# A change to a kernel

A Trainium2 kernel in raw Bass. Each change is traced through the code before it is run; then its result is given, and at the end why.

## The inputs

From the reference program:

~~~python
D_MODEL = 1024
BATCH = 1
SEQ = 1024
DEPTH = 1
N_HEADS_A = 8
N_KV_HEADS_A = 2
HEAD_DIM_A = 64
GROUP_A = N_HEADS_A // N_KV_HEADS_A
N_IDX_HEADS = 4
IDX_DIM = 64
TOPK_MAX = 256
N_HEADS_B = 8
Q_LORA = 384
KV_LORA = 256
NOPE_DIM = 64
ROPE_DIM = 32
V_DIM_B = 64
ROPE_THETA = 10000.0
D_FF = 4 * D_MODEL
PLE_DIM = 256
Q_BLOCK = 128
EPS = 1e-6
IN_SIZES = (
    N_HEADS_A * HEAD_DIM_A,
    N_KV_HEADS_A * HEAD_DIM_A,
    N_KV_HEADS_A * HEAD_DIM_A,
    N_IDX_HEADS * IDX_DIM,
    IDX_DIM,
    N_IDX_HEADS,
    Q_LORA,
    KV_LORA,
    ROPE_DIM,
    D_MODEL,
    D_MODEL,
)
D_IN = sum(IN_SIZES)
kernel_name = "hybrid_dsa_mla_gated_block"
_drawn_inputs = setup_inputs
def setup_inputs(seed: int = 0) -> dict:
    key = jax.random.key(seed)
    ks = jax.random.split(key, 20)
    x = jax.random.normal(ks[0], (BATCH, SEQ, D_MODEL), jnp.float32)
    p = jax.random.normal(ks[1], (DEPTH, BATCH, SEQ, PLE_DIM), jnp.float32)
    offsets = jax.random.randint(ks[2], (BATCH, 1), 0, 4096, dtype=jnp.int32)
    positions = (jnp.arange(SEQ, dtype=jnp.int32)[None, :] + offsets).astype(jnp.int32)
    L = DEPTH
    return {
        "x": x,
        "p": p,
        "positions": positions,
        "g_mix": _gain(ks[3], (L, D_MODEL)),
        "w_in": _dense(ks[4], (L, D_MODEL, D_IN), D_MODEL),
        "g_cq": _gain(ks[5], (L, Q_LORA)),
        "w_uq": _dense(ks[6], (L, Q_LORA, N_HEADS_B * (NOPE_DIM + ROPE_DIM)), Q_LORA),
        "g_ckv": _gain(ks[7], (L, KV_LORA)),
        "w_ukv": _dense(ks[8], (L, KV_LORA, N_HEADS_B * (NOPE_DIM + V_DIM_B)), KV_LORA),
        "w_pa": _dense(ks[9], (L, N_HEADS_A * HEAD_DIM_A, D_MODEL), N_HEADS_A * HEAD_DIM_A),
        "w_pb": _dense(ks[10], (L, N_HEADS_B * V_DIM_B, D_MODEL), N_HEADS_B * V_DIM_B),
        "w_out": _dense(ks[11], (L, D_MODEL, D_MODEL), D_MODEL),
        "g_mlp": _gain(ks[12], (L, D_MODEL)),
        "w_ff1": _dense(ks[13], (L, D_MODEL, D_FF), D_MODEL),
        "w_ff2": _dense(ks[14], (L, D_FF, D_MODEL), D_FF),
        "g_ple": _gain(ks[15], (L, D_MODEL)),
        "w_ple_gate": _dense(ks[16], (L, D_MODEL, D_MODEL), D_MODEL),
        "w_ple": _dense(ks[17], (L, PLE_DIM, D_MODEL), PLE_DIM),
        "g_final": _gain(ks[18], (D_MODEL,)),
    }
def setup_inputs(seed=0):
    import zlib
    import numpy as np
    out = dict(_drawn_inputs(seed))
    spreads = {}
    factors = {'g_cq': 8.0, 'g_ckv': 8.0, 'g_mlp': 3.407, 'g_ple': 8.0, 'g_final': 2.895}
    for name, (base, spread) in spreads.items():
        noise = np.random.default_rng([zlib.crc32(name.encode()), seed]).standard_normal(out[name].shape)
        drawn = base * np.exp(spread * noise) if base else spread * noise
        out[name] = __import__('jax').numpy.asarray(drawn.astype(out[name].dtype))
    for name, factor in factors.items():
        out[name] = (out[name] * factor).astype(out[name].dtype)
    return out
~~~

## The kernel

This version passes the check below. Parts that the changes do not touch are left out, as marked.

~~~python
import itertools
from contextlib import ExitStack
import concourse.bass as bass
from concourse import mybir
P = 128
F32 = mybir.dt.float32
F32R = mybir.dt.float32r
BF16 = mybir.dt.bfloat16
I32 = mybir.dt.int32
ALU = mybir.AluOpType
ACT = mybir.ActivationFunctionType
AXIS = mybir.AxisListType
# ... lines 13 to 28 left out
KT, WCOL = 4, 256
# ... lines 30 to 60 left out
def build(nc, x, p, positions, g_mix, w_in, g_cq, w_uq, g_ckv, w_ukv, w_pa, w_pb, w_out, g_mlp, w_ff1, w_ff2,
          g_ple, w_ple_gate, w_ple, g_final, out):
    _, S, D = x.shape
    FF = w_ff1.shape[2]
    QL, KVL, PL = w_uq.shape[1], w_ukv.shape[1], w_ple.shape[1]
    TT = S // P
    DT = D // P
    QT, KVT = QL // P, KVL // P
    HALF = S // 2
# ... lines 70 to 77 left out
    assert (S, D) == (1024, 1024) and QT == 3 and KVT == 2
    GATES_N = 2 * D // (2 * WCOL)
    OUT_N = D // (2 * WCOL)
    CHUNK = 4
    FFN = FF // (CHUNK * P)
# ... lines 83 to 85 left out
    x2, p2, out2 = x[0], p[0, 0], out[0]
    wi, uq, ukv, pa, pb, wo = w_in[0], w_uq[0], w_ukv[0], w_pa[0], w_pb[0], w_out[0]
    f1, f2, pg, pw = w_ff1[0], w_ff2[0], w_ple_gate[0], w_ple[0]
    gates_d = nc.dram_tensor("gates_scratch", (2 * D // P, P, S), F32, kind="Internal").ap()
    rope_d = nc.dram_tensor("rope_scratch", (2, P, S), F32, kind="Internal").ap()
    h_d = nc.dram_tensor("h_scratch", (D // P, P, S), F32, kind="Internal").ap()
# ... lines 92 to 94 left out
    with ctx:
# ... lines 96 to 100 left out
        MISC = 198 * K
# ... lines 102 to 112 left out
        x_tok = at("x_tok", R1, [TT, D])
# ... lines 114 to 128 left out
        gmix_row = at("gmix_row", R2, [D])
        merged_lo = at("merged_lo", R2, [DT, S], F32R)
        gated = at("gated", R2 + 32 * K, [2, S])
        p_tok = at("p_tok", R2 + 20 * K, [TT, PL])
# ... lines 133 to 135 left out
        b_hi = [at(f"b_hi{j}", o * K, [7, HALF], F32R) for j, o in enumerate((56, 104, 24, 40))]
        b_lo = [at(f"b_lo{j}", o * K, [7, HALF], F32R) for j, o in enumerate((70, 118, 136, 152))]
# ... lines 138 to 143 left out
        u_one = at("u_one", 16 * K, [HALF])
        u_two = [at(f"u_two{j}", o * K, [HALF]) for j, o in enumerate((18, 172))]
# ... lines 146 to 177 left out
        rms = at("rms", MISC, [S])
# ... lines 179 to 181 left out
        gfin_row = at("gfin_row", MISC + 4 * K, [D])
# ... lines 183 to 196 left out
        eps_c = col("eps")
# ... lines 198 to 216 left out
        ps = ctx.enter_context(nc.psum_tensor("ps", [P, 8, HALF], F32))
        def bank(b, n=1):
            return ps[:, b:b + n, :].rearrange("p b n -> p (b n)")
# ... lines 220 to 298 left out
        sq_summed = sem("sq_summed")
        root_done = sem("root_done")
# ... lines 301 to 305 left out
        h_in = [sem(f"h_in{q}") for q in range(2 * OUT_N)]
# ... lines 307 to 323 left out
        hid_in = [sem(f"hid_in{k}") for k in range(CHUNK)]
        hid_hi_done = sem("hid_hi_done")
        hid_lo_done = sem("hid_lo_done")
        p_loaded = sem("p_loaded")
# ... lines 328 to 352 left out
        FIN_GROUP = OUT_GROUP + 2 * OUT_N + 1 + 4 * FFN + 4 * OUT_N
        FF2_SLAB, PLE_SLAB = 55, 55 + 4 * FFN
        SQ3 = 2 * OUT_N + 1
# ... lines 356 to 359 left out
        IDX_UNITS = [(i, pair, c, min(HALF, KEYS[i] - c)) for i in range(SELECT_FROM, TT)
                     for pair in range(IDX_HEADS // 2) for c in range(0, KEYS[i], HALF)]
# ... lines 362 to 407 left out
        SLOPES = [2.0 ** (-8.0 * (hd + 1) / HEADS) for hd in range(HEADS)]
# ... lines 409 to 419 left out
        BANK_BLOCKS = HALF // P
# ... lines 421 to 453 left out
        def pieces_of(n):
            br, i, _ = STEPS[n]
            return 1 if br == "A" else -(-KEYS[i] // HALF)
# ... lines 457 to 473 left out
        def _(sp):
# ... lines 475 to 566 left out
            sp.wait_ge(pv_done, NB)
            load_gates(0)
            with sp.Fori(0, DT // 2 - 1) as i:
                at_.loop(i, 2, 0)
                load(wt(pb, 0, KT, (i + 1) * WCOL, WCOL))
                load(wt(pa, 0, KT, (i + 1) * WCOL, WCOL))
                sp.wait_ge(gated_ready, i + 1)
                load_gates(i + 1)
                at_.end(DT // 2 - 1)
            for q in range(2 * OUT_N):
                load_kn(wo, q * WCOL)
                if q < 2:
                    sp.wait_ge(gated_ready, DT // 2)
                else:
                    freed(sp, (OUT_GROUP + q - 2) % 2, free_count(OUT_GROUP + q - 2))
                sp.dma_start(xs[:, q % 2, :, :], x2.rearrange("(t q) d -> q t d", q=P)
                             [:, :, q * WCOL:(q + 1) * WCOL]).then_inc(xs_loaded[q % 2], 16)
            def load_unit(u):
                for par in range(2):
                    sp.dma_start(f_raw[u % 2][:, par, :, :],
                                 f1.rearrange("(k a q) c -> a q k c", a=2, q=P)[par][:, :, u * WCOL:(u + 1) * WCOL]
                                 ).then_inc(f_in[u % 2], 16)
            def store_unit(u):
                sp.wait_ge(hid_sq, 2 * (u + 1))
                for c in range(2):
                    sp.dma_start(hid_d[2 * u + c], c_out[u % 2][c][:, :]).then_inc(hid_stored[u % 2], 16)
            def load_hid(i, k):
                sp.dma_start(hid_lo[i % 2][k][:, :].bitcast(F32), hid_d[CHUNK * i + k]).then_inc(hid_in[k], 16)
            def load_ff2(n):
                i, j = n // 4, n % 4
                load(f2[i * (CHUNK * P):(i + 1) * (CHUNK * P), j * WCOL:(j + 1) * WCOL].rearrange("(k q) c -> q k c", q=P))
            sp.wait_ge(lo_ready, at_.slabs)
            load_unit(0)
            freed(sp, OUT_GROUP % 2, free_count(OUT_GROUP + 2))
            load_unit(1)
            for u in range(2, UNITS_1 + 1):
                sp.wait_ge(a_lo_done, POS[u - 2, "P4"] + 1)
                wait_sum(sp, u - 2, 4)
                if u < UNITS_1:
                    load_unit(u)
                else:
                    load_ff2(0)
                    load_ff2(1)
                if u >= 3:
                    store_unit(u - 3)
            sp.wait_ge(a_used, POS[UNITS_1 - 1, "P2"] + 1)
            for b in range(2):
                sp.wait_ge(hid_stored[b], 32)
            for k in range(CHUNK - 1):
                load_hid(0, k)
# ... lines 617 to 622 stand in the diff
            for b in range(2):
                sp.wait_ge(hid_stored[b], 32 * (UNITS_1 // 2))
# ... lines 625 to 636 stand in the diff
                        load_hid(n // 4 + 1, k)
                load_ff2(n)
            for q in range(2 * OUT_N):
                load_kn(pg, q * WCOL)
                load(wt(pw, 0, 2, q * WCOL, WCOL), 2)
            sp.wait_ge(sq_summed, 2)
            sp.dma_start(gfin_row[:, :], g_final.partition_broadcast(P)).then_inc(gfin_loaded, 16)
            for t in range(TT):
                sp.wait_ge(fin_out, t + 1)
                sp.dma_start(out2[t * P:(t + 1) * P, :], fin_stage(t)).then_inc(stored[t % 4], 16)
            for b in range(4):
                sp.wait_ge(stored[b], 16 * TT // 4)
        @block.gpsimd
        def _(pool):
            at_ = Place()
            with nc.allow_non_contiguous_dma(reason="gain and position columns, one float per partition"):
                for c, g in ((g_cq_c, g_cq[0]), (g_ckv_c, g_ckv[0]), (g_mlp_c, g_mlp[0]), (g_ple_c, g_ple[0])):
                    pool.dma_start(c, g.rearrange("(k q) -> q k", q=P)).then_inc(const_cols, 16)
                pool.dma_start(pos_ci[:, :], positions[0].rearrange("(t q) -> q t", q=P)).then_inc(const_cols, 16)
            pool.memset(ident[:, :], 0.0).then_inc(consts_half, 1)
            pool.memset(ones[:, :], 1.0).then_inc(consts_ready, 1)
            pool.wait_ge(consts_half, 1)
            pool.affine_select(out=ident[:, :], in_=ident[:, :], compare_op=ALU.not_equal, fill=1.0, base=0,
                               pattern=[[-1, P]], channel_multiplier=1).then_inc(consts_ready, 1)
            def lo_parts(k):
                for _ in range(k):
                    s, first, num, _ = at_.slab()
                    pool.wait_ge(hi_ready, num + 1)
                    pool.tensor_tensor(lo_of(first)[:, :, :], w_raw[s][:, :, :], hi_of(first)[:, :, :].bitcast(F32),
                                       ALU.subtract).then_inc(lo_ready, 1)
            lo_parts(2)
            pool.wait_ge(near_dist, SELECT_FROM)
            for i in range(SELECT_FROM):
                diag = sc[:, SC_AT[i] + i * P:SC_AT[i] + KEYS[i]]
                pool.affine_select(out=diag, in_=diag, compare_op=ALU.is_ge, fill=-NEG, base=0,
                                   pattern=[[-1, P]], channel_multiplier=1).then_inc(near_masked, 1)
            lo_parts(4)
            for i in range(SELECT_FROM, TT):
                diag = sc[:, SC_AT[i] + i * P:SC_AT[i] + KEYS[i]]
                pool.wait_ge(rel_used, IDX_HEADS * (i - SELECT_FROM + 1))
                pool.affine_select(out=diag, in_=diag, compare_op=ALU.is_ge, fill=LOWEST, base=0,
                                   pattern=[[-1, P]], channel_multiplier=1).then_inc(far_masked, 1)
                if i == TT - 2:
                    lo_parts(1)
            lo_parts(7)
            def latent_lo(c):
                full, dst_lo, dst_hi, total, first, before = LATENTS[c][0:6]
                pool.wait_ge(c_hi, c + 1)
                pool.tensor_tensor(dst_lo, full, dst_hi.bitcast(F32), ALU.subtract).then_inc(c_lo, 1)
                if not first:
                    pool.wait_ge(c_sq, c + 1)
                    if before >= 1:
# ... lines 689 to 716 left out
            lo_loop(OUT_N, 4)
# ... lines 718 to 736 left out
            for trips, n in ((FFN, 4), (OUT_N, 6)):
                lo_loop(trips, n)
        @block.scalar
        def _(act):
# ... lines 741 to 764 left out
            for t in range(TT):
# ... lines 766 to 773 left out
                act.activation(rstd_c[:, t % 2:t % 2 + 1], ss_c[:, t % 2:t % 2 + 1], ACT.Sqrt,
                               bias=eps_c, scale=1.0 / D).then_inc(row_std, 1)
# ... lines 776 to 785 left out
            link(act.activation(stage[lo:hi, :], stage[lo:hi, :], ACT.Sin, scale=inv_c[lo:hi, 1:2]))
# ... lines 787 to 807 left out
            for g in range(2):
# ... lines 809 to 811 left out
                for j in range(2):
                    last = act.activation(qa[:, 2 * g + j, :], tile_ps(half, j), ACT.Copy,
                                          scale=q_scale[:, 2 * g + j:2 * g + j + 1])
# ... lines 815 to 821 left out
            def latent(c, src, last):
# ... lines 823 to 830 left out
                ins = act.activation(full, src, ACT.Copy, scale=gain)
# ... lines 832 to 878 left out
            for part in range(2):
# ... lines 880 to 885 left out
                if part == 0:
                    half = group()
                    act.activation(rms_c[:, 0, :], tile_ps(half, 0), ACT.Sqrt, bias=eps_c, scale=1.0 / QL)
                    act.activation(rms_c[:, 1, :], tile_ps(half, 1), ACT.Sqrt, bias=eps_c, scale=1.0 / KVL).then_inc(
                        psum_free[half], 1)
            half = group()
            act.activation(q_norm, tile_ps(half, 0)[:, 0:TT], ACT.Copy, scale=1.0 / SCALE_B)
# ... lines 893 to 907 left out
            for g in range(2):
                half = group(2 * g)
                for j in range(4):
                    t = 4 * g + j
                    last = act.activation(vb[:, t, :], bank(4 * half + j), ACT.Copy, scale=kv_norm[:, t:t + 1])
# ... lines 913 to 925 left out
            def copy_inv(br):
                for half in range(2):
                    u = UNIT_AT["inv", br, half]
                    copy_unit(u, inv_t[0:2 * HEADS, half * HALF:(half + 1) * HALF], bank(u % RING)[0:2 * HEADS, :])
# ... lines 930 to 934 left out
            for n in range(N + 3):
                if n >= 3:
                    take_y(n - 3)
                for e in range(2):
                    if 1 <= n <= N:
                        copy_turned(n - 1, e)
                    if n < N:
# ... lines 942 to 945 left out
                        act.activation(prob, prob, ACT.Exp, bias=shift_c[:, m % 4:m % 4 + 1],
                                       scale=q_norm[:, i:i + 1] if br == "B" else SLOPES[hd],
# ... lines 948 to 966 left out
            def norm_hi_part(gain, k):
                act.activation(n2_hi[:, bass.ds(k, 1), :].rearrange("q a n -> q (a n)"),
                               h[:, bass.ds(k, 1), :].rearrange("q a n -> q (a n)"), ACT.Copy,
                               scale=gain[:, bass.ds(k, 1)]).then_inc(norm_hi, 1)
# ... lines 971 to 975 left out
            for q in range(2 * OUT_N):
                if q < 2 * OUT_N - 1:
# ... lines 978 to 981 left out
                for c in range(2):
                    if c == 1:
                        act.wait_ge(h_copied, 2 * q + 1)
                    act.activation(n_pair[:, c, :], tile_ps(half, c), ACT.Copy,
                                   scale=g_mlp_c[:, 2 * q + c:2 * q + c + 1]).then_inc(n_done, 1)
                def take_squares():
                    act.wait_ge(h_copied, 2 * (q + 1))
                    act.wait_ge(sq_pair, q)
                    act.activation(gated[:, :, :], hp[:, :, :], ACT.Square).then_inc(h_sq, 1)
                    act.dma_start(h_d[2 * q:2 * q + 2].rearrange("a q n -> q a n"), hp[:, :, :]).then_inc(h_spilled, 16)
                if q < 2 * OUT_N - 1:
                    take_squares()
                if q == 2 * OUT_N - 2:
                    act.wait_ge(slab_used, at_.slabs + 1)
                act.wait_ge(n_done, 2 * (q + 1))
                act.activation(b_hi[q][:, B11, :], n_pair[:, 0, 0:HALF], ACT.Copy).then_inc(b_hi_done, 1)
                act.activation(b_hi[q][:, B21:B22 + 1, :].rearrange("q a n -> q (a n)"), n_pair[:, 1, :],
                               ACT.Copy).then_inc(b_hi_done, 1)
                for j, (t, at0) in enumerate(((t12, T1), (t34, T3))):
                    act.wait_ge(t_ready, 4 * q + (3 if j == 0 else 4))
                    act.activation(b_hi[q][:, at0:at0 + 2, :].rearrange("q a n -> q (a n)"), t[:, :],
                                   ACT.Copy).then_inc(b_hi_done, 1)
                    if q == 2 * OUT_N - 1 and j == 0:
                        first_hi(4)
                        first_hi(5)
                if q == 2 * OUT_N - 2:
                    for o in range(4):
                        first_hi(o)
            take_squares()
            def copy_chain(u, name):
                act.wait_ge(a_used, POS[u, name] + 1)
                if name == "P6":
                    if u >= 2:
                        act.wait_ge(c12_done, u - 1)
                    dst = u_two[u % 2]
                else:
                    if name == "P1":
                        before = (c11_done, u) if u < 2 else (c22_done, u)
                    else:
                        before = ((c11_done, 2), (c22_done, 1))[u] if u < 2 else (c11_done, u + 1)
                    if before[1] > 0:
                        act.wait_ge(*before)
                    dst = u_one
                act.activation(dst[:, :], unit_bank(u, 0), ACT.Copy).then_inc(u_copied, 1)
            def hid_square(u, c):
                for t in ("11", "12") if c == 0 else ("21", "22"):
                    act.wait_ge(relu_done, RELU_AT[u, t])
                act.activation(c_out[u % 2][c][:, :], c_out[u % 2][c][:, :], ACT.Square).then_inc(hid_sq, 1)
            def hid_high(i, k):
                act.wait_ge(hid_in[k], 16 * (i + 1))
                act.activation(hid_hi[i % 2][k][:, :], hid_lo[i % 2][k][:, :].bitcast(F32), ACT.Copy).then_inc(hid_hi_done, 1)
            HI_AT = {0: (6,), 4: (7, 8), 5: (9, 10), 6: (11,), 7: (12, 13)}
            for o, (u, name) in enumerate(PRODUCTS):
                if name in ("P1", "P6", "P7"):
# ... lines 1036 to 1041 stand in the diff
                            act.wait_ge(sq_ready, SQ3)
# ... lines 1043 to 1053 stand in the diff
                    hid_square(PRODUCTS[o - 1][0], 0)
                if o == POS[UNITS_1 - 2, "P3"]:
                    hi_parts(1)
                if o == POS[UNITS_1 - 1, "P6"]:
                    hi_parts(1)
                if o == POS[UNITS_1 - 1, "P5"]:
                    for k in range(CHUNK - 1):
                        hid_high(0, k)
                if o == POS[UNITS_1 - 1, "P4"]:
                    hid_high(0, CHUNK - 1)
            hid_square(UNITS_1 - 1, 1)
            hid_square(UNITS_1 - 1, 0)
            def root():
                hi_parts(1)
                act.wait_ge(sq_summed, 2)
                act.activation(rms[:, :], tile_ps((at_.groups + 1) % 2, 0), ACT.Sqrt, bias=eps_c,
                               scale=1.0 / D).then_inc(root_done, 1)
                hi_parts(1)
            for i in range(FFN):
                for q in range(4):
                    hi_parts(1)
                    half, done, _, free = at_.group(1)
                    if i < FFN - 1:
                        complete(act, done)
                        hid_high(i + 1, q)
                        continue
                    freed(act, half, free)
                    for k in (2 * q, 2 * q + 1):
                        if k >= 2:
                            act.wait_ge(sq_ready, SQ3 + k - 1)
# ... lines 1084 to 1090 stand in the diff
            root()
            for q in range(2 * OUT_N):
                if q:
                    hi_parts(2 if q < 3 else 1)
                half, _, _, free = at_.group(2)
                act.wait_ge(gate_in, q + 1)
                freed(act, half, free)
                act.activation(tmp[:, q % 2, :, :], tmp[:, q % 2, :, :], ACT.Sigmoid).then_inc(gate_fn, 1)
                at_.group(1)
                if q < 3:
                    hi_parts(1)
            act.activation(fin_c[:, 0:1], eps_c, ACT.Sqrt).then_inc(fin_ss, 1)
            for t in range(TT):
                group()
                act.activation(squares[:, t % 2, :], fin_bank(t), ACT.Square,
                               accum_out=ss_c[:, t % 2:t % 2 + 1]).then_inc(fin_ss, 1)
                act.wait_ge(fin_ss, t + 2)
                act.activation(fin_c[:, t % 4:t % 4 + 1], ss_c[:, t % 2:t % 2 + 1], ACT.Sqrt,
                               bias=eps_c, scale=1.0 / D).then_inc(fin_std, 1)
        @block.vector
        def _(dve):
            at_ = Place()
            steps = [0]
            def link(ins):
                steps[0] += 1
                ins.then_inc(dve_step, 1)
                dve.wait_ge(dve_step, steps[0])
            def group(slabs=0, turn=False):
                half, done, _, free = at_.group(slabs, turn)
                complete(dve, done)
                return half
            dve.memset(eps_c, EPS).then_inc(row_ready, 1)
            link(dve.memset(rows[0:1, :, :], 0.0))
            half_rope = ROPE // 2
            for j in range(half_rope):
                dve.memset(rows[0:1, 0, j:P:half_rope], THETA ** (-j / half_rope))
            signs = rows[0:1, 1, :].rearrange("q (g h j) -> q g h j", h=2, j=half_rope)
            dve.memset(signs[:, :, 0, :], -1.0)
            dve.memset(signs[:, :, 1, :], 1.0).then_inc(row_ready, 1)
            for t in range(YT):
                for j in range(2):
                    dve.memset(q_scale[j * HEAD_DIM:(j + 1) * HEAD_DIM, t:t + 1], SCALE_A / SLOPES[2 * t + j])
            def x_lo(t):
                half, _, _, _ = at_.group()
                dve.wait_ge(n_hi_done, t + 1)
                dve.tensor_tensor(n_lo[:, :, t * P:(t + 1) * P],
                                  bank(4 * half, 2).rearrange("q (k n) -> q k n", k=DT),
                                  n_hi[:, :, t * P:(t + 1) * P].bitcast(F32), ALU.subtract).then_inc(psum_free[half], 1)
            dve.wait_ge(gains_loaded, 16)
            dve.wait_ge(col_done, 1)
# ... lines 1141 to 1274 left out
            def scale_y(br, p):
                dve.wait_ge(y_copied, y_steps(br, p))
                for half in range(2):
                    u = UNIT_AT["spread", br, p, half]
                    dve.wait_ge(turned, u + 1)
                    y = y_of(br)[:, p, half * HALF:(half + 1) * HALF]
# ... lines 1281 to 1343 left out
            def inverse(n):
                dve.wait_ge(root_done, n)
                link(dve.reciprocal(rms[:, :], rms[:, :]))
# ... lines 1347 to 1356 left out
            first, second = slice(0, HALF), slice(HALF, S)
            for q in range(2 * OUT_N):
# ... lines 1359 to 1374 left out
                if q < 2 * OUT_N - 1:
# ... lines 1376 to 1381 left out
                    dve.tensor_tensor(b_lo[q][:, at0:at0 + n, :].rearrange("q a n -> q (a n)"), src,
                                      b_hi[q][:, at0:at0 + n, :].rearrange("q a n -> q (a n)").bitcast(F32),
                                      ALU.subtract).then_inc(b_lo_done, 1)
            pair_sums(2 * OUT_N - 1)
            def sums_of_blocks(u):
                dve.wait_ge(f_in[u % 2], 32 * (u // 2 + 1))
                dve.wait_ge(a_lo_done, POS[u - 1, "P7"] + 1)
                dve.tensor_tensor(s_raw[0][:, :, :], block_of(u, "A21"), block_of(u, "A22"), ALU.add).then_inc(s_done, 1)
                if u == 1:
                    dve.wait_ge(s_first, 4)
                else:
                    dve.wait_ge(s_done, 4 * (u - 2) + 4)
                dve.wait_ge(s_done, 4 * (u - 1) + 1)
                dve.tensor_tensor(s_raw[1][:, :, :], s_raw[0][:, :, :], block_of(u, "A11"), ALU.subtract).then_inc(s_done, 1)
                dve.tensor_tensor(s_raw[2][:, :, :], block_of(u, "A11"), block_of(u, "A21"), ALU.subtract).then_inc(s_done, 1)
            def last_sum(u):
                dve.wait_ge(a_lo_done, POS[u - 1, "P3"] + 1)
                dve.wait_ge(s_done, 4 * (u - 1) + 2)
                dve.tensor_tensor(s_raw[3][:, :, :], block_of(u, "A12"), s_raw[1][:, :, :], ALU.subtract).then_inc(s_done, 1)
            def wait_chain(u, name):
                dve.wait_ge(u_copied, COPY_AT[u, name] + 1)
            def add_c11(u):
                if u == 1:
                    dve.wait_ge(h_spilled, 16 * 2 * OUT_N)
                if u >= 2:
                    dve.wait_ge(hid_stored[u % 2], 32 * (u // 2))
                dve.wait_ge(a_used, POS[u, "P2"] + 1)
                wait_chain(u, "P1")
                dve.tensor_tensor(c_out[u % 2][0][:, first], u_one[:, :], unit_bank(u, 1), ALU.add).then_inc(c11_done, 1)
            def add_c22(u):
                wait_chain(u, "P7")
                dve.tensor_tensor(c_out[u % 2][1][:, second], u_one[:, :], unit_bank(u, 2), ALU.add).then_inc(c22_done, 1)
            def add_c12(u):
                dve.wait_ge(a_used, POS[u, "P3"] + 1)
                dve.tensor_tensor(c_out[u % 2][0][:, second], u_two[u % 2][:, :], unit_bank(u, 2), ALU.add).then_inc(c12_done, 1)
            def relu(u, c, part, done, src=None):
                if src is None:
                    dve.wait_ge(done, u + 1)
                dst = c_out[u % 2][c][:, part]
                dve.scalar_tensor_tensor(dst, dst if src is None else src, 0.0, rms[:, part], ALU.max,
                                         ALU.mult).then_inc(relu_done, 1)
            def take_c21(u):
                dve.wait_ge(a_used, POS[u, "P4"] + 1)
                relu(u, 1, first, None, unit_bank(u, 0))
                dve.wait_ge(relu_done, RELU_AT[u, "21"])
                dve.sem_inc(c21_done, 1)
            def hid_low(i, k):
                dve.wait_ge(hid_hi_done, CHUNK * i + k + 1)
                dve.tensor_tensor(hid_lo[i % 2][k][:, :], hid_lo[i % 2][k][:, :].bitcast(F32),
                                  hid_hi[i % 2][k][:, :].bitcast(F32), ALU.subtract).then_inc(hid_lo_done, 1)
# ... lines 1432 to 1439 stand in the diff
            last_sum(1)
            take_c21(0)
            add_c12(0)
            relu(0, 0, second, c12_done)
            sums_of_blocks(2)
            for u in range(1, UNITS_1):
                if u == UNITS_1 - 1:
                    for k in range(CHUNK - 1):
                        hid_low(0, k)
                add_c22(u)
                relu(u, 1, second, c22_done)
                if u + 1 < UNITS_1:
                    last_sum(u + 1)
                    add_c11(u + 1)
                    relu(u + 1, 0, first, c11_done)
                take_c21(u)
                if u == UNITS_1 - 1:
                    hid_low(0, CHUNK - 1)
                add_c12(u)
                relu(u, 0, second, c12_done)
                if u + 2 < UNITS_1:
                    sums_of_blocks(u + 2)
            def add_out(q):
                half = group(1)
                pair = h[:, 2 * q:2 * q + 2, :].rearrange("q a n -> q (a n)")
                dve.tensor_tensor(pair, pair, bank(4 * half, 4), ALU.add).then_inc(psum_free[half], 1)
            for i in range(FFN):
                for q in range(4):
                    if i == 0:
                        dve.wait_ge(h_in[q], 16)
                    add_out(q)
                    if i < FFN - 1:
                        hid_low(i + 1, q)
                        continue
                    for k in (2 * q, 2 * q + 1):
                        dve.wait_ge(h_sq, 4 + k + 1)
                        if k >= 1:
                            dve.wait_ge(sq_ready, SQ3 + k)
                            dve.tensor_tensor(sq_sum[:, :], sq_sum[:, :], h_squares[:, k % 2, :], ALU.add).then_inc(sq_ready, 1)
                        else:
# ... lines 1480 to 1486 stand in the diff
                                      pt_hi[:, :, :].rearrange("q a n -> q (a n)").bitcast(F32),
                                      ALU.subtract).then_inc(psum_free[half], 1)
            inverse(3)
            for q in range(2 * OUT_N):
                half = group(2)
                for t in range(2):
                    dve.tensor_tensor(tmp[:, q % 2, t, :], tile_ps(half, t), rms[:, :], ALU.mult).then_inc(
                        gate_in if t == 0 else psum_free[half], 1)
                half = group(1)
                dve.wait_ge(gate_fn, q + 1)
                for part in [slice(0, S)] if q < 2 * OUT_N - 1 else [slice(0, HALF), slice(HALF, S)]:
                    gate = tmp[:, q % 2, :, part]
                    pair = h[:, 2 * q:2 * q + 2, part]
                    ins = dve.tensor_tensor(gate, gate, ps[:, 4 * half:4 * half + 4, :].rearrange(
                        "q (a t) n -> q a (t n)", a=2)[:, :, part], ALU.mult)
                    if part.stop == S:
                        ins.then_inc(psum_free[half], 1)
                        freed(dve, half, free_count(at_.groups - 1))
                    else:
                        link(ins)
                    dve.tensor_tensor(pair, pair, gate, ALU.add).then_inc(h_final, 1)
            dve.wait_ge(gfin_loaded, 16)
            for t in range(TT):
                at_.group()
                r = fin_c[:, t % 4:t % 4 + 1]
                dve.wait_ge(fin_std, t + 1)
                link(dve.reciprocal(r, r))
                if t >= 4:
                    dve.wait_ge(stored[t % 4], 16 * (t // 4))
                dve.scalar_tensor_tensor(fin_stage(t), fin_bank(t), r, gfin_row[:, :], ALU.mult,
                                         ALU.mult).then_inc(fin_out, 1)
        @block.tensor
        def _(pe):
            at_ = Place()
            def group():
                half, _, before, _ = at_.group()
                freed(pe, half, before)
                return half
            def product(half, tiles, slabs, moving, open_=False, first_wait=None, after=None):
                total = sum(nk for nk in slabs)
                k = 0
                for nk in slabs:
                    s, first, num, _ = at_.slab()
                    pe.wait_ge(lo_ready, num + 1)
                    for kk in range(nk):
                        if first_wait:
                            first_wait(k)
                        xh, xl = moving(k)
                        for j, (c, w) in enumerate(tiles):
                            wh, wl = hi_of(first)[:, kk, c:c + w], lo_of(first)[:, kk, c:c + w]
                            for wm, xm, a, z in ((wh, xh, True, False), (wh, xl, False, False), (wl, xh, False, True)):
                                for t in range(2):
                                    last = pe.matmul(bank(4 * half + 2 * j + t)[0:w, :], wm,
                                                     xm[:, t * HALF:(t + 1) * HALF],
# ... lines 1541 to 1576 left out
            def qa_step(n):
# ... lines 1578 to 1583 left out
                for wm, xm, a, z in ((wh, xh, True, False), (wh, xl, False, False), (wl, xh, False, True)):
                    for t in range(2):
                        last = pe.matmul(bank(4 * half + 2 * j + t), wm, xm[:, t * HALF:(t + 1) * HALF],
# ... lines 1587 to 1621 left out
            for c in range(2):
                for t in range(2):
                    last = pe.matmul(bank(4 * half + 2 * c + t), ones[:, :], rms_c[:, c, t * HALF:(t + 1) * HALF],
# ... lines 1625 to 1627 left out
            def three(outs, sides, first, last):
                (wh, wl), xs2 = sides
                for w, x, a, z in ((wh, 0, True, False), (wh, 1, False, False), (wl, 0, False, True)):
                    for t, o in enumerate(outs):
                        ins = pe.matmul(o, w, xs2[x][:, t * HALF:(t + 1) * HALF], start=first and a, stop=last and z)
# ... lines 1633 to 1635 left out
            def swap_rows(half, j, x):
                for t in range(2):
                    last = pe.matmul(bank(4 * half + 2 * j + t), perm[:, :], x[:, t * HALF:(t + 1) * HALF],
# ... lines 1639 to 1697 left out
            def scores_b(n):
                _, i, p = STEPS[n]
                q = slice(i * P, (i + 1) * P)
                chunks = [(c, min(HALF, KEYS[i] - c)) for c in range(0, KEYS[i], HALF)]
                own, other = (qr, qr_other) if p % 2 == 0 else (qr_other, qr)
                for c, w in chunks:
                    for e in range(2):
# ... lines 1705 to 1707 left out
                        pe.matmul(bank(S_BANK + 2 * e + c // HALF)[:, 0:w], qn[r, p, q], kn[r, p, c:c + w],
                                  start=True, stop=False)
                for e in range(2):
                    for lower, (c, w) in enumerate(chunks):
                        r = slice(lower * HEAD_DIM + e * ROPE, lower * HEAD_DIM + (e + 1) * ROPE)
                        pe.matmul(bank(S_BANK + 2 * e + c // HALF)[:, 0:w],
                                  (other if lower else own)[r, p // 2, q], kr[r, c:c + w],
                                  start=False, stop=True).then_inc(s_ready[e], 1)
            def scores_a(n):
                _, i, p = STEPS[n]
                q = slice(i * P, (i + 1) * P)
                for c in range(0, KEYS[i], HALF):
                    w = min(HALF, KEYS[i] - c)
                    for e in range(2):
# ... lines 1722 to 1724 left out
                        last = pe.matmul(bank(S_BANK + 2 * e + c // HALF)[:, 0:w], qa[r, p, q],
# ... lines 1726 to 1763 left out
            def spread_inverse(br, p):
                wait_copies(pe, UNIT_AT["inv", br, 1])
                for half in range(2):
                    u = UNIT_AT["spread", br, p, half]
                    unit_free(u)
                    pe.matmul(bank(u % RING), spread[0:2 * HEADS, p, :, :].rearrange("q e d -> q (e d)"),
                              inv_t[0:2 * HEADS, half * HALF:(half + 1) * HALF], start=True, stop=True).then_inc(turned, 1)
# ... lines 1771 to 1794 left out
                    pe.wait_ge(y_copied, N)
                half = group()
                product(half, FULL, (KT,), lambda k: (ya_hi[:, k, :], ya_lo[:, k, :]),
                        first_wait=(lambda k: pe.wait_ge(y_split, k + 1)) if i == 0 else None)
            with pe.Fori(0, OUT_N) as i:
                at_.loop(i, 4, 2, 2)
                for j in range(2):
                    half = group()
                    product(half, FULL, (KT, KT), lambda k: (merged_hi[:, k, :], merged_lo[:, k, :]), open_=True,
                            first_wait=lambda k: pe.wait_ge(m_lo_done, k // 2 + 1))
                    pe.wait_ge(xs_loaded[j], i * 16 + 16)
                    for c in range(2):
                        for t in range(TT):
                            last = pe.matmul(bank(4 * half + 2 * c, 2)[:, t * P:(t + 1) * P],
                                             xs[:, j, t, c * P:(c + 1) * P], ident[:, :], start=False,
                                             stop=(t % 4 == 3))
                    last.then_inc(turn_done, 1)
                at_.end(OUT_N)
            pe.wait_ge(ones_again, 1)
            def square_sums(banks, ready):
                pe.wait_ge(sq_ready, ready)
                for t in range(2):
                    last = pe.matmul(bank(banks[t]), ones[:, :], sq_sum[:, t * HALF:(t + 1) * HALF],
                                     start=True, stop=True)
                last.then_inc(sq_summed, 1)
            PLACE = {"P1": 0, "P6": 0, "P7": 0, "P4": 0, "P2": 1, "P5": 2, "P3": 2}
            def first_product(o, pairs):
                u, name = PRODUCTS[o]
                if pairs.start == 0:
                    pe.wait_ge(a_lo_done, o + 1)
                    if u < 2 and name == "P1":
                        freed(pe, (OUT_GROUP + u) % 2, free_count(OUT_GROUP + 2 + u))
                    if name in ("P1", "P2", "P5") and u >= 2:
                        pe.wait_ge({"P1": c21_done, "P2": c11_done, "P5": c12_done}[name], u - 1)
                    if name in ("P6", "P7", "P4"):
                        pe.wait_ge(u_copied, COPY_AT[u, {"P6": "P1", "P7": "P6", "P4": "P7"}[name]] + 1)
                    if name == "P3":
                        pe.wait_ge(c22_done, u + 1)
                b = SECOND[name]
                for j in pairs:
                    if u < 2:
                        pe.wait_ge(b_lo_done, 4 * j + PIECE[b] + 1)
                    for w, x, a, z in ((a_hi, b_hi, True, False), (a_hi, b_lo, False, False), (a_lo, b_hi, False, True)):
                        last = pe.matmul(unit_bank(u, PLACE[name]), w[o % 10][:, j, :], x[j][:, b, :],
                                         start=name in ("P1", "P2", "P5") and j == 0 and a, stop=j == KT - 1 and z,
                                         skip_group_check=name in ("P6", "P7", "P4", "P3"))
                if pairs.stop == KT:
                    last.then_inc(a_used, 1)
            for o in range(4):
                first_product(o, range(0, KT - 1))
            for o in range(4):
# ... lines 1846 to 1852 stand in the diff
                g = at_.groups
                def sums():
                    freed(pe, g % 2, free_count(g - 2))
                    square_sums((4 * (g % 2), 4 * (g % 2) + 1), SQ3 + DT)
                product(half, FULL, (KT, KT), residual, first_wait=lambda k: pe.wait_ge(norm_lo, k + 1),
                        after=lambda k: sums() if k == DT - 3 else None)
                pe.wait_ge(root_done, 3)
            def ff2_product(i, q):
                half = group()
                if i == 0 and q < 2:
                    u = UNITS_1 - 2 + q
                    pe.wait_ge(c11_done, u + 1)
                    pe.wait_ge(c12_done, u + 1)
                    pe.wait_ge(c21_done, u + 1)
                product(half, FULL, (KT,), lambda k: (hid_hi[i % 2][k][:, :], hid_lo[i % 2][k][:, :]),
                        first_wait=(lambda k: pe.wait_ge(hid_lo_done, CHUNK * i + k + 1)) if q == 0 else None)
            assert at_.slabs == FF2_SLAB and (at_.groups - OUT_GROUP) % 2 == 0
# ... lines 1870 to 1876 stand in the diff
                        for t in range(TT):
                            last = pe.transpose(bank(4 * half + 2 * f, 2)[:, t * P:(t + 1) * P],
                                                p_tok[:, t, f * P:(f + 1) * P], ident[:, :])
                    last.then_inc(turn_done, 1)
            for q in range(2 * OUT_N):
                if q == 0:
                    first_project()
                else:
                    project(moving=residual)
                half = group()
                product(half, FULL, (2,), lambda k: (pt_hi[:, k, :], pt_lo[:, k, :]))
            for t in range(TT):
                if t % 4 == 0:
                    pe.wait_ge(h_final, 2 * OUT_N + t // 4)
                if t < 4:
                    freed(pe, (FIN_GROUP + t // 2) % 2, free_count(FIN_GROUP + t // 2 - 2))
                else:
                    pe.wait_ge(fin_out, t - 3)
                at_.group()
                for k in range(DT):
                    last = pe.transpose(fin_bank(t)[:, k * P:(k + 1) * P], h[:, k, t * P:(t + 1) * P], ident[:, :])
                last.then_inc(turn_done, 1)
_INS = ['x', 'p', 'positions', 'g_mix', 'w_in', 'g_cq', 'w_uq', 'g_ckv', 'w_ukv', 'w_pa', 'w_pb', 'w_out', 'g_mlp',
        'w_ff1', 'w_ff2', 'g_ple', 'w_ple_gate', 'w_ple', 'g_final']
def kernel(**inputs):
    import numpy as _np
    import concourse.bacc as _bacc
    from concourse import mybir as _mybir
    from concourse.bass_utils import run_bass_kernel_spmd as _run
    nc = _bacc.Bacc("TRN2", target_bir_lowering=False, num_devices=1)
    arrays, args = {}, []
    for name in _INS:
        a = _np.ascontiguousarray(inputs[name])
        arrays[f"in_{name}_dram"] = a
        args.append(nc.dram_tensor(f"in_{name}_dram", a.shape, _mybir.dt.from_np(a.dtype), kind="ExternalInput").ap())
    args.append(nc.dram_tensor("out_0_dram", inputs["x"].shape, _mybir.dt.float32, kind="ExternalOutput").ap())
    build(nc, *args)
    r = _run(nc, [arrays], core_ids=[0])
    return r.results[0]["out_0_dram"]
~~~

## The check

Each version is built for the chip and then run in the instruction-level simulator with its race detector on. The run must end, and the outputs must be finite and agree with the reference within bounds. A version can fail by a data race, a semaphore race, a deadlock, NaN or inf, wrong values, a read of memory that it has not written, or a refusal by the build. The simulator fills memory that was never written with NaN and refuses most reads of bytes that still belong to an earlier tile. The race detector takes semaphore waits and drains, with what follows from them, as order. Queue order serves between TensorE's matmuls and transposes, except in the row-tile case below; on another engine it does not order a compute instruction's write after an earlier compute instruction's read, whatever the distance. It also counts as data races, when nothing orders them, two engines on one PSUM bank and 32-partition quadrant, reads included; two matmuls from different row tiles of one tiling mode into one bank and quadrant; and two Pool instructions in which different Q7 cores both read or both write the same 16 partitions, the cores being counted from each operand's start partition. A wait on an engine's compute instruction covers its earlier compute instructions. Most reads of SBUF or PSUM bytes last written under another tensor's name are refused, padding included.

## Change 1, to the kernel above

~~~diff
--- before.py
+++ after.py
@@ -617,6 +617,7 @@
             store_unit(UNITS_1 - 2)
             sp.wait_ge(a_used, POS[UNITS_1 - 1, "P5"] + 1)
             load_hid(0, CHUNK - 1)
+            load_ff2(2)
             store_unit(UNITS_1 - 1)
             sp.wait_ge(a_used, LAST)
             sp.wait_ge(c12_done, UNITS_1)
@@ -625,12 +626,15 @@
             def load_h(q):
                 sp.dma_start(h[:, 2 * q:2 * q + 2, :], h_d[2 * q:2 * q + 2].rearrange("a q n -> q a n")).then_inc(h_in[q], 16)
             load_h(0)
+            load_h(1)
+            load_ff2(3)
+            load_h(2)
             for k in range(CHUNK):
                 load_hid(1, k)
-            for q in range(1, 2 * OUT_N):
-                load_h(q)
-            sp.dma_start(p_tok[:, :, :], p2.rearrange("(t q) d -> q t d", q=P)).then_inc(p_loaded, 16)
-            for n in range(2, 4 * FFN):
+            load_h(3)
+            for n in range(4, 4 * FFN):
+                if n == 6:
+                    sp.dma_start(p_tok[:, :, :], p2.rearrange("(t q) d -> q t d", q=P)).then_inc(p_loaded, 16)
                 if n % 4 == 2 and 1 <= n // 4 < FFN - 1:
                     sp.wait_ge(slab_used, FF2_SLAB + 4 * (n // 4))
                     for k in range(CHUNK):
@@ -1036,6 +1040,11 @@
                     if (u, name) == (0, "P7"):
                         act.wait_ge(sq_ready, SQ3)
                     copy_chain(u, name)
+                if o == 5:
+                    act.wait_ge(sq_summed, 1)
+                    for t in range(2):
+                        act.activation(rms[:, t * HALF:(t + 1) * HALF], bank(4 * t + 3), ACT.Sqrt, bias=eps_c,
+                                       scale=1.0 / D).then_inc(root_done, 1)
                 for ahead_o in HI_AT.get(o, ()) if o < 8 else (o + 6,):
                     if ahead_o < LAST:
                         if ahead_o == 7:
@@ -1043,11 +1052,6 @@
                         if ahead_o in (8, 9):
                             act.wait_ge(b_lo_done, 4 * 2 * OUT_N)
                         first_hi(ahead_o)
-                if o == 7:
-                    act.wait_ge(sq_summed, 1)
-                    for t in range(2):
-                        act.activation(rms[:, t * HALF:(t + 1) * HALF], bank(4 * t + 3), ACT.Sqrt, bias=eps_c,
-                                       scale=1.0 / D).then_inc(root_done, 1)
                 if name == "P3" and u < UNITS_1 - 1:
                     hid_square(u, 1)
                 if o >= 1 and PRODUCTS[o - 1][1] == "P3":
@@ -1084,7 +1088,7 @@
                         act.activation(h_squares[:, k % 2, :], h[:, k, :], ACT.Square).then_inc(h_sq, 1)
                     for k in (2 * q, 2 * q + 1):
                         norm_hi_part(g_ple_c, k)
-                if i == 0:
+                if i == 1:
                     half = group()
                     act.activation(pt_hi[:, :, :].rearrange("q a n -> q (a n)"), bank(4 * half, 4), ACT.Copy).then_inc(
                         pt_hi_done, 1)
@@ -1432,8 +1436,8 @@
             add_c11(0)
             sums_of_blocks(1)
             add_c11(1)
+            inverse(2)
             add_c22(0)
-            inverse(2)
             relu(0, 0, first, c11_done)
             relu(1, 0, first, c11_done)
             relu(0, 1, second, c22_done)
@@ -1480,7 +1484,7 @@
                             dve.tensor_copy(sq_sum[:, :], h_squares[:, k % 2, :]).then_inc(sq_ready, 1)
                     for k in (2 * q, 2 * q + 1):
                         norm_lo_part(g_ple_c, k)
-                if i == 0:
+                if i == 1:
                     half, _, _, _ = at_.group()
                     dve.wait_ge(pt_hi_done, 1)
                     dve.tensor_tensor(pt_lo[:, :, :].rearrange("q a n -> q (a n)"), bank(4 * half, 4),
@@ -1846,7 +1850,7 @@
                 first_product(o, range(KT - 1, KT))
             for o in range(4, LAST):
                 first_product(o, range(0, KT))
-                if o == 6:
+                if o == 5:
                     square_sums((3, 7), SQ3)
             def first_project():
                 half = group()
@@ -1870,7 +1874,7 @@
             for i in range(FFN):
                 for q in range(4):
                     ff2_product(i, q)
-                if i == 0:
+                if i == 1:
                     half = group()
                     pe.wait_ge(p_loaded, 16)
                     for f in range(2):
~~~

### Trace

1. Hunks, in order.
 - SP tail: `load_ff2(2)` is issued after `load_hid(0, CHUNK - 1)`. It touches `w_raw` and the slab semaphores.
 - SP: new order `load_h(0)`, `load_h(1)`, `load_ff2(3)`, `load_h(2)`, four `load_hid(1, k)`, `load_h(3)`. The ff2 loop starts at 4 and the `p_tok` load moves to n == 6.
 - ACT: the second root (banks 3 and 7 into `rms`, `root_done`) moves from o == 7 to o == 5, before the look-ahead `first_hi` calls (two hunks).
 - ACT: the `pt_hi` group moves from after i == 0 to after i == 1.
 - DVE: `inverse(2)` moves ahead of `add_c22(0)`.
 - DVE: the `pt_lo` group moves to i == 1.
 - PE: `square_sums((3, 7), SQ3)` moves from o == 6 to o == 5.
 - PE: the p transposes move to i == 1.

2. Sizes: OUT_N = 1024/512 = 2, CHUNK = 4, FFN = 4096/512 = 8, SQ3 = 5, FF2_SLAB = 55. Slab n of ff2 is number 55 + n, still issued as 0, 1, 2, 3, 4, ..., so SP's numbering matches the consumers.

3. Can the early `load_ff2(2)` overwrite something live? The body of `load` and the slot count of `w_raw` are left out. A slot is 4 × 256 floats, 4 KiB; `f_raw[u % 2]` is 2 × 4 × 256 floats, 8 KiB. `load_unit(0)` waits `lo_ready, at_.slabs`, which fits `f_raw[0]` lying over the staging slots. `load_unit(1)` instead waits for an output group to be freed. `load_ff2(0)` and `load_ff2(1)` go out where unit UNITS_1 would have loaded `f_raw[0]`. All this fits two staging slots, with slab 57 reusing slab 55's slot after its `lo_ready`. A third slot is not shown, and nothing printed points to one.

4. Does that load block SP in a cycle? With two slots it needs slab 55's low part. ACT makes the high part at `POS[UNITS_1 - 2, "P3"]`, before the last unit ends. The low part comes on Pool in the final `lo_loop`, after whatever Pool does for the products. Those depend on stores only through `hid_stored[u % 2] >= 32 * (u // 2)` in `add_c11`; for the last unit that is the store of unit UNITS_1 - 3, already issued. `hid_high(0, CHUNK - 1)` needs `load_hid(0, 3)`, issued just before. `store_unit(UNITS_1 - 1)` is needed only by later reloads. No cycle.

5. `load_ff2(3)` stands before `load_hid(1, k)`. It needs slab 56's low part; ACT makes that high part at `POS[UNITS_1 - 1, "P6"]`, before the FFN loop. Slab 58 does not wait for `hid_high(1, q)`. `load_ff2(4)` needs slab 57, whose `hi_parts(1)` is the first line of ACT's i = 0, q = 0. All `load_hid(1, k)` are issued by then. The `load_h` calls have one semaphore each in `h_in[q]`, keep the preceding waits on `a_used, LAST`, `c12_done` and `hid_stored`, and DVE still waits `h_in[q]` before `add_out(q)`. Closed.

6. The move of p. At n = 6 SP issues the p load, then waits `slab_used >= 55 + 4`, the end of i = 0. PE waits `p_loaded, 16` only after i = 1, whose slabs are n = 4 to 7. The p load does not wait on i = 1, so no circle. Its start at n = 6 is later than before, so it has every earlier order. Could its longer life let another tile overwrite `p_tok`? The new interval covers writes to `hid_*[0]` for chunk 2. Formerly `p_tok` already lived while `hid_*[0]` was in use and `hid_*[1]` was written in i = 0, so overlap with either would already have corrupted it. The ff2 staging and high/low storage likewise ran through several slabs then. `tmp` and `h_squares` work comes only at the end.

7. Are groups and counts consistent? PE, ACT and DVE all place the extra group after q = 3 of i = 1. From the first FFN group, i = 0 takes relative groups 0–3, i = 1 takes 4–7, p takes 8, and i = 2 starts at 9. Formerly p was 4. The total is unchanged, so FIN_GROUP is too. Each group makes one `psum_free` increment: `add_out` makes one, and the `pt_lo` subtraction makes one. The p group adds one `turn_done` and no slab, as before. ACT's first read of the p bank is behind `group()`, DVE's is behind `pt_hi_done`, and PE's next use of that half is behind `freed`. The DVE and ACT `continue` statements belong to the q loop, so `if i == 1` is reached.

8. Where does product 5 fall? PRODUCTS is left out, but its start can be bounded. For o = 0 to 3 pairs 0..2 run before any `a_used`; P6 and P7 would need copies of finished products, so they are not there. Unit 1's P5 needs `sums_of_blocks(1)`, which waits on unit 0's P7. The first four therefore come from (0,P1), (0,P2), (0,P5), (1,P1), (1,P2), with (1,P1) among them, since leaving it and its dependent (1,P2) out leaves only three.

9. Are banks 3 and 7 free at the earlier `square_sums`? The bank map of `unit_bank` is left out; PLACE uses three banks of each half, consistent with 3 and 7 remaining spare. The `freed` calls for u = 0 and u = 1 at P1 have both occurred by o = 3, so both output halves are released. The DVE and ACT readers are thus finished. ACT reads 3 and 7 after `sq_summed, 1`; PE works on other banks meanwhile.

10. Can ACT's wait at o == 5 deadlock? PE's product 5 needs high part 5, produced by `first_hi(5)` before this loop, and copies of products before 5, all issued by ACT already. `square_sums` needs `sq_ready >= 5`, given by DVE's `pair_sums` before its chain work. The look-ahead for o == 5, (9, 10), comes after the wait, but product 5 does not use it.

11. The suspicious pairing is `inverse(2)` before `add_c22(0)`: does ACT need `c22_done` before the root? `copy_chain(1, "P7")` waits `c22_done, 1`. By step 8, (0,P6), (1,P6) and (0,P7) must precede (1,P7) and none can be below o = 4, so (1,P7) is at o ≥ 7. (0,P7) waits `c11_done, 2`, and both `add_c11` calls still precede `inverse(2)`. (0,P3), which waits `c22_done`, must follow (0,P7), at o ≥ 6. So ACT reaches the root without `c22_done`; DVE then continues. The wait under `if ahead_o == 7` runs at o = 4 and is on `sq_ready`, so it does not require `c22_done`.

12. Is `rms` ordered? ACT writes both halves behind `sq_summed`, which carries PE's `sq_ready` wait and hence DVE's earlier pair work. `inverse(2)` waits `root_done`; its `link` waits the reciprocal. Every `relu` follows. The Trainium skill's Vector page warns that the DRAIN does not make a same-engine read-after-write safe; `dve.wait_ge(dve_step, steps[0])` supplies the wait. The later use of banks 3 and 7 by ff2 is behind `c11_done` for the last units, issued after DVE's `root_done` wait.

13. No fault was found. The riskiest new accesses are the early `load_ff2(2)`, whose slot wait is unprinted, and the DVE/ACT exchange around `inverse(2)`, closed by (1,P7) lying at o ≥ 7 and both `add_c11` calls remaining earlier. The forecast is a pass, with residual doubt over unseen aliases and the `load` wait.

Verdict before the run: it passes the check (chance of passing: 82 in 100).

### Result

The version failed with a semaphore race.

~~~text
SemaphoreRace: SP (I-583) increments semaphore 222:hid_in1 from 32 to 48 and is not ordered after Activation (I-3076)'s wait for it >= 32, which can be met by SP (I-572) (incremented it to 32) and also by this update: on hardware the wait may pass after either.
~~~

## Trying a fix

The message sets ACT's `hid_high(1, 1)` wait, `hid_in[1] >= 32`, against SP's `load_hid(2, 1)`, which raises it to 48 at n == 6. That load waits only for `slab_used >= 59`. Slab 58's `hi_parts(1)` stands before `hid_high(1, 1)` in ACT's i = 0, q = 1, so its use orders neither that wait nor the increment to 32. Formerly `load_h(1)` and `load_ff2(2)`, `load_ff2(3)` followed `load_hid(1, k)`; waits on them covered those increments. The change puts them ahead, most decisively `load_ff2(3)`. `hid_in[2]` and `hid_in[3]` have the same gap. A repair can order the reload after the counted increments. A wait on each semaphore at the reload does so for every chunk and keeps the new load order.

~~~diff
--- before.py
+++ after.py
@@ -639,4 +639,5 @@
                     sp.wait_ge(slab_used, FF2_SLAB + 4 * (n // 4))
                     for k in range(CHUNK):
+                        sp.wait_ge(hid_in[k], 16 * (n // 4 + 1))
                         load_hid(n // 4 + 1, k)
                 load_ff2(n)
~~~

At n == 6 SP waits for 32 on each `hid_in[k]` and then adds the 16 that make 48, so that increment follows those ACT's wait counted. For later chunks the count is 16 * (n // 4 + 1), equal to all earlier loads. Those loads were issued without any dependence on this wait, so no deadlock arises. No semaphore total or buffer changes. The remaining risk is a later fault around the moved p group, which the first stop could have hidden. Chance of passing: 88 in 100.

The patched version passed the check.

The run confirms that the added `hid_in[k]` waits remove this race, and no second fault showed; the patched version was not run on a chip. The patch cures the fault and keeps the change's load order; SP gives up only issuing each reload before the previous chunk's loads have landed. The body of `hi_parts` is left out, so the try's placing of slab 58's high part at q = 1 rests on counting the printed calls. The try's "most decisively `load_ff2(3)`" is not borne out: `load_h(1)` left after `load_hid(1, k)` would also have covered them.

## Why change 1 failed

For a wait for at least a count, an uncounted increment is safe when ordered after the wait or after the increments that it counted. This is the race detector's rule for semaphores.

Before the change the second order held. DVE's `dve.wait_ge(h_in[q], 16)` for q = 1 preceded `add_out(1)`, which frees the half that PE needs for q = 3 of trip 0. As `load_h(1)` then followed `load_hid(1, k)`, that wait covered them.

A chip can be harmed: the Trainium skill's DMA page says two DMAs in flight on one semaphore can let a wait pass before the first has landed. ACT could then read stale `hid_lo[1][1]`.

The trace in hindsight. Step 6 went wrong. It quoted "then waits `slab_used >= 55 + 4`, the end of i = 0" and tested it only for a circle and for buffer overlap. It never asked what that wait orders for the reused semaphore `hid_in[k]`. Step 13 then named `load_ff2(2)` and the exchange around `inverse(2)` as the riskiest places, and the fault was in neither exchange nor slot wait.

Step 5 came close with "Slab 58 does not wait for `hid_high(1, q)`". That is true of the load of slab 58, which is what the step was judging. The use of slab 58 is another matter: ACT runs `hid_high(1, 0)` before making its high part, but `hid_high(1, q)` for q = 1 to 3 only after it, so that use orders only the first. The step noted one semaphore per load for `h_in` but did not look at `hid_in`, where `load_hid(i, k)` adds 16 to the same semaphore for each i. It also did not ask what a wait on `h_in[1]` had covered while `load_h(1)` still came after `load_hid(1, k)`.

Step 6's overlap argument, that earlier coexistence "would already have corrupted it", is inference from a passing kernel, not an order. It is not what failed.

To carry over. When a change moves or advances DMA loads, list which waits on the moved loads also covered earlier loads of the same queue. For each reused completion semaphore, check that the next load is ordered after the consumer's wait or after the increments that the wait counts; another engine's being done with the buffer need not supply either.
